# A change to a kernel

A Trainium2 kernel in raw Bass. Each change is traced through the code before it is run; then its result is given, and at the end why.

## The inputs

From the reference program:

~~~python
D_MODEL = 1024
BATCH = 1
SEQ = 512
DEPTH = 2
GRID_W = 64
D_MIX = D_MODEL
ATTN_WIDTH = D_MIX // 2
SSD_WIDTH = D_MIX - ATTN_WIDTH
HEAD_DIM = 64
N_Q_HEADS = ATTN_WIDTH // HEAD_DIM
N_KV_HEADS = 2
KV_WIDTH = N_KV_HEADS * HEAD_DIM
Q_BLOCK = 128
ROPE_THETA = 10000.0
ROPE_AXIS_DIM = HEAD_DIM // 2
SSD_HEAD_DIM = 64
SSD_HEADS = SSD_WIDTH // SSD_HEAD_DIM
SSD_GROUPS = 2
D_STATE = 128
D_CONV = 5
CONV_PAD = D_CONV // 2
CHUNK = 128
CONV_CH = SSD_WIDTH + 2 * SSD_GROUPS * D_STATE
DT_MIN = 0.001
DT_MAX = 0.1
D_IN_PROJ = ATTN_WIDTH + 2 * KV_WIDTH + SSD_WIDTH + CONV_CH + 2 * SSD_HEADS
D_FF = -(-8 * D_MODEL // (3 * 256)) * 256
EPS = 1e-6
SWA_Q_HEADS = 8
SWA_KV_HEADS = 2
WINDOW = 128
BLOCK = 128
DIFF_HEADS = 4
DIFF_QK_DIM = 64
DIFF_V_DIM = 2 * DIFF_QK_DIM
D_FF_2 = ((8 * D_MODEL // 3 + 127) // 128) * 128
CONV_WIDTH = 3
NEG = -1e30
SWA_Q = SWA_Q_HEADS * HEAD_DIM
SWA_KV = SWA_KV_HEADS * HEAD_DIM
DIFF_Q = DIFF_HEADS * 2 * DIFF_QK_DIM
def setup_inputs(seed=0):
    out = dict(first_inputs(seed))
    for name, value in second_inputs(seed + 1).items():
        if name != "x":
            out[name + "_2"] = value
    return out
def setup_inputs(seed=0):
    import zlib
    import numpy as np
    out = dict(_drawn_inputs(seed))
    spreads = {}
    factors = {'q_norm_w': 8.0,
     'k_norm_w': 8.0,
     'norm_ffn_w': 2.749,
     'g_attn_2': 2.987,
     'qn_a_2': 8.0,
     'kn_a_2': 8.0,
     'sink_2': 8.0,
     'qn_b_2': 7.747,
     'kn_b_2': 8.0,
     'lk2_2': 4.905,
     'subln_2': 3.865,
     'g_ffn_2': 3.123,
     'conv_b_2': 4.474}
    for name, (base, spread) in spreads.items():
        noise = np.random.default_rng([zlib.crc32(name.encode()), seed]).standard_normal(out[name].shape)
        drawn = base * np.exp(spread * noise) if base else spread * noise
        out[name] = __import__('jax').numpy.asarray(drawn.astype(out[name].dtype))
    for name, factor in factors.items():
        out[name] = (out[name] * factor).astype(out[name].dtype)
    return out
~~~

## The kernel

This version passes the check below. Parts that the changes do not touch are left out, as marked.

~~~python
from contextlib import ExitStack
import numpy as np
import concourse.bass as bass
from concourse import mybir
F32 = mybir.dt.float32
F32R = mybir.dt.float32r
BF16 = mybir.dt.bfloat16
ALU = mybir.AluOpType
ACT = mybir.ActivationFunctionType
AX = mybir.AxisListType
P = 128
D_MODEL, SEQ, LAYERS = 1024, 512, 2
KT = D_MODEL // P
TB = SEQ // P
HD = 64
# ... lines 16 to 18 left out
COLS = 256
GW = KT * COLS
QUARTERS = D_MODEL // COLS
IN_A, IN_B = 10, 9
# ... lines 23 to 52 left out
def build(nc, weights, params_a, params_b, consts, x_in, x_out):
    with ExitStack() as ctx:
# ... lines 55 to 82 left out
        neg_max = sb("neg_max", [P, 32])
# ... lines 84 to 97 left out
        h_mix_hi, h_mix_lo = mix["h_mix_hi"], mix["h_mix_lo"]
# ... lines 99 to 126 left out
        with ExitStack() as stage:
            B = overlay(stage, "space_b_early",
# ... lines 129 to 134 left out
            for n, shape, dt in (("b_va", [P, TB, 128], F32), ("b_vb", [P, TB, 512], F32),
                                 ("b_kd_hi", [P, 2, SEQ], F32R), ("b_kd_lo", [P, 2, SEQ], F32R)):
                B[n] = stage.enter_context(nc.sbuf_tensor(n, shape, dt))
# ... lines 138 to 151 left out
        banks = ctx.enter_context(nc.psum_tensor("bank", [P, 8, 512], F32))
        bank = [banks[:, j, :] for j in range(8)]
        def both_banks(pair, width):
            return banks[:, pair[0]:pair[1] + 1, 0:width]
# ... lines 156 to 183 left out
        t_done = sem("t_done")
        t_hi_done = sem("t_hi_done")
        t_free = sem("t_free")
        s_done, max_done, e_done, pt_done, o_done = (
            sem(n) for n in ("s_done", "max_done", "e_done", "pt_done", "o_done"))
# ... lines 189 to 192 left out
        ds_done, dmax_done, de_done, dw_done, dpt_done, dptc, do_done, do_free = (
            sem(n) for n in ("ds_done", "dmax_done", "de_done", "dw_done", "dpt_done", "dptc", "do_done", "do_free"))
# ... lines 195 to 207 left out
        d_done, sc_done, dec_ready, ym_done, yi_done, y_taken = (
            sem(n) for n in ("d_done", "sc_done", "dec_ready", "ym_done", "yi_done", "y_taken"))
# ... lines 210 to 261 left out
        def _(act):
# ... lines 263 to 268 left out
            def split_half(g, part):
                s = g % 2
                act.wait_ge(w_in[s], 16 * (g // 2))
                act.wait_ge(bank_done, 2 * (g - 2) + 2)
                cols = slice(part * GW // 2, (part + 1) * GW // 2)
                nc.scalar.activation(w_hi[s][:, cols], w_raw[s][:, cols], ACT.Copy)
                if part == 1:
                    act.drain().then_inc(w_hi_done, 1)
# ... lines 277 to 343 left out
            def tile_hi(count, base, dst, scale=None):
                act.wait_ge(t_done, base + count + 1)
                kw = {} if scale is None else {"scale": scale}
                nc.scalar.activation(dst, bank[turn_bank(base, count)][:, :], ACT.Identity, **kw).then_inc(t_hi_done, 1)
            def pair_exp(lay, i, par_, width, probs):
                act.wait_ge(max_done, 32 * lay + 2 * i + par_ + 1)
                if i >= 2:
                    act.wait_ge(pt_done, 32 * lay + 2 * (i - 2) + par_ + 1)
                c = 2 * i + par_
                nc.scalar.activation(probs[i % 2][par_][:, 0:width], bank[S_BANKS[i % 2][par_]][:, 0:width], ACT.Exp,
                                     bias=neg_max[:, c:c + 1], accum_out=denom[:, c:c + 1]).then_inc(e_done, 1)
            def pair_copy(lay, u, width, pts):
                act.wait_ge(pt_done, 32 * lay + 2 * u + 1)
                if u >= 2:
                    act.wait_ge(o_done, 32 * lay + 2 * (u - 2) + 2)
                nc.scalar.activation(pts[u % 2][0][:, 0:width], bank[PT_BANKS[0]][:, 0:width], ACT.Copy).then_inc(ptc[0], 1)
            def factors_copy(lay, t, r_sb):
                act.wait_ge(r_done, 4 * lay + t + 1)
                nc.scalar.activation(r_sb[:, :], bank[3][:, :], ACT.Copy).then_inc(r_taken, 1)
            def out_hi(lay, t, on, hi):
                act.wait_ge(o_free, 4 * lay + t + 1)
                nc.scalar.activation(hi[:, :, t * P:(t + 1) * P], on[:, :].rearrange("p (j q) -> p j q", q=P),
                                     ACT.Identity).then_inc(o_hi_done, 1)
# ... lines 367 to 390 left out
            def evict_pair(g, half, dst, func=ACT.Copy, squares=None, free_at=None):
                act.wait_ge(bank_done, done_with(g + 1, half))
                for t in (2 * half, 2 * half + 1):
                    j = pair_bank(g, t)
                    last = nc.scalar.activation(dst(t), bank[j][:, :], func, scale=rstd[:, t:t + 1])
                    if squares is not None:
                        if free_at is not None:
                            act.wait_ge(rope_ready, free_at + 5)
                        last = nc.scalar.activation(squares[:, t, 0:512], bank[j][:, :], ACT.Square, scale=rstd[:, t:t + 1])
                        act.drain().then_inc(hsq_done, 1)
                    last.then_inc(bank_free[j], 1)
                act.drain().then_inc(qk_raw, 1)
# ... lines 403 to 412 left out
            for lay in range(LAYERS):
# ... lines 414 to 429 left out
                def turned_hi(m):
                    tile_hi(m, 10 * lay, h_mix_hi[:, m, :])
# ... lines 432 to 460 left out
                nc.scalar.activation(tiny[:, 0:16], par[:, A_ALOG:A_ALOG + 16], ACT.Exp).then_inc(dt_s, 1)
# ... lines 462 to 473 left out
                def prefix_decays():
                    act.wait_ge(pfx_done, lay + 1)
                    nc.scalar.activation(A["a_pfx"][:, :], bank[4][:, 0:192], ACT.Exp).then_inc(pfx_ready, 1)
# ... lines 477 to 509 left out
                for m in range(4):
                    turned_hi(m)
                evict_z(0)
                conv_act(7)
                def decay(u):
                    w, d = divmod(u, 2)
# ... lines 516 to 522 stand in the diff
                        act.wait_ge(m_ready, 8 * lay + 2 * (c - 1))
                    at = 256 * (c % 2)
# ... lines 525 to 540 left out
                    act.drain().then_inc(yn_done, 1)
                def late_silu():
# ... lines 543 to 557 stand in the diff
                    if i >= 5 and i % 4 == 1:
                        factors_copy(lay, (i - 5) // 4, A["a_r"])
# ... lines 560 to 563 left out
                    if i >= 7 and i % 4 == 3:
                        out_hi(lay, (i - 7) // 4, A["a_on"], A["a_ot_hi"])
# ... lines 566 to 587 left out
            for l in range(LAYERS):
# ... lines 589 to 592 left out
                nc.scalar.activation(lam[:, 2:4], lam[:, 0:2], ACT.Exp).then_inc(lam_out, 1)
                split_hi(g0 + 2)
                act.wait_ge(rstd_ready, 2 * lay + 1)
                for half in range(2):
                    evict_pair(g0, half, lambda t: B["b_qa"][:, t, :], squares=B["b_squares"])
# ... lines 598 to 601 left out
                def turned_hi(m):
                    hi = B["b_kd_hi"][:, m, :] if m < 2 else h_mix_hi[:, m - 2, :] if m < 10 else B["b_kt_hi"][:, m - 10, :]
                    tile_hi(m, tb, hi)
                for at, name, squares, free_at in ((3, "b_qb", B["b_squares2"], None), (5, "b_kb", B["b_squares"], 13 * l + 8)):
                    split_hi(g0 + at + 2)
                    for half in range(2):
                        evict_pair(g0 + at, half, lambda t: B[name][:, t, :], squares=squares, free_at=free_at)
# ... lines 609 to 632 stand in the diff
                        act.wait_ge(dpt_done, 16 * l + i - 1)
# ... lines 634 to 639 stand in the diff
                        act.wait_ge(do_done, 16 * l + u - 1)
                    nc.scalar.activation(pts[0][u % 2][:, :], bank[(7, 0)[u % 2]][:, :], ACT.Copy).then_inc(dptc, 1)
                def diff_squares(t):
                    act.wait_ge(do_free, 4 * l + t + 1)
                    for h in range(4):
                        nc.scalar.activation(sq[0][:, h * P:(h + 1) * P], B["b_dm"][:, t, h * P:(h + 1) * P], ACT.Square,
# ... lines 646 to 656 stand in the diff
                for m in range(4):
                    tile_hi(14 + m, tb, h_mix_hi[:, 4 + m, :], mix_scale[:, 4 + m:5 + m])
                for g in range(QUARTERS):
                    after_out(lay, g0 + IN_B + g, 2 * g)
                feed_forward(lay, True)
        @block.vector
        def _(dve):
            def split_lo(g):
                s = g % 2
                cols = slice(0, width_of(g))
# ... lines 667 to 711 left out
            def tables(par, dst, kinds, rope0, axes):
# ... lines 713 to 715 left out
                for n, (wcol, factor) in enumerate(kinds):
# ... lines 717 to 719 left out
                    for a in range(axes):
# ... lines 721 to 726 left out
            def rope_stat(squares_at, t, H, col, squares):
                dve.wait_ge(hsq_done, squares_at)
                nc.vector.tensor_reduce(ssq[:, t, col:col + H], squares[:, t, 0:H * HD].rearrange("p (h d) -> p h d", d=HD), AX.X, ALU.add)
                dve.drain()
# ... lines 731 to 736 stand in the diff
                at = 0
                for raw, heads, kind, dsts in pieces:
                    x = raw.rearrange("p (h d) -> p h d", d=HD)
                    m = m1[:, at * HD:(at + heads) * HD].rearrange("p (h d) -> p h d", d=HD)
                    nc.vector.tensor_tensor(m, x, table[:, 2 * kind, t, :].unsqueeze(1).to_broadcast([P, heads, HD]), ALU.mult)
                    parts.append((x, m, heads, kind, dsts, at))
                    at += heads
                for x, m, heads, kind, dsts, at in parts:
                    s3 = sqs[:, at * HD:(at + heads) * HD].rearrange("p (h d) -> p h d", d=HD)
                    for a in range(axes):
                        for half in range(2):
                            to, of = (a * 2 + half) * e, (a * 2 + 1 - half) * e
# ... lines 749 to 754 stand in the diff
                dve.wait_ge(hrs_ready, count + 1)
                for x, m, heads, kind, dsts, at in parts:
                    r = head_rs[:, t, col + at:col + at + heads].unsqueeze(2).to_broadcast([P, heads, HD])
                    for d in dsts:
                        n = d.shape[-1] // HD
                        last = nc.vector.tensor_tensor(d.rearrange("p (h d) -> p h d", d=HD), m[:, 0:n, :], r[:, 0:n, :], ALU.mult)
                last.then_inc(rope_ready, 1)
            def tile_lo(count, base, hi, lo, scale=None):
                dve.wait_ge(t_hi_done, base + count + 1)
                src = bank[turn_bank(base, count)][:, :]
# ... lines 765 to 768 left out
            def pair_max(lay, i):
                for par_ in range(2):
                    c = 2 * i + par_
                    dve.wait_ge(s_done, 32 * lay + c + 1)
                    nc.vector.tensor_reduce(neg_max[:, c:c + 1], bank[S_BANKS[i % 2][par_]][:, :], AX.X, ALU.max,
                                            negate=True).then_inc(max_done, 1)
            def pair_copy(lay, u, width, pts):
                dve.wait_ge(pt_done, 32 * lay + 2 * u + 2)
                if u >= 2:
                    dve.wait_ge(o_done, 32 * lay + 2 * (u - 2) + 2)
                nc.vector.tensor_copy(pts[u % 2][1][:, 0:width], bank[PT_BANKS[1]][:, 0:width]).then_inc(ptc[1], 1)
# ... lines 780 to 783 left out
            def out_lo(lay, t, on, hi, lo):
                dve.wait_ge(o_hi_done, 4 * lay + t + 1)
                ts_ = slice(t * P, (t + 1) * P)
# ... lines 787 to 856 left out
            for lay in range(LAYERS):
# ... lines 858 to 862 left out
                tables(par, A["a_table"], [(A_QN, HD ** -0.5), (A_KN, 1.0)], C_ROPE, 2)
# ... lines 864 to 870 left out
                split_lo(g0 + 4)
# ... lines 872 to 880 stand in the diff
                    dve.drain()
# ... lines 882 to 896 left out
                def turned_lo(m):
                    tile_lo(m, 10 * lay, h_mix_hi[:, m, :], h_mix_lo[:, m, :])
# ... lines 899 to 941 left out
                rope_a(2)
# ... lines 943 to 950 left out
                conv_start(4)
# ... lines 952 to 962 stand in the diff
                for m in range(4):
                    turned_lo(m)
# ... lines 965 to 1031 left out
                def split_lo_quarter(g, n):
                    s, part = g % 2, n % 4
                    cols = slice(part * GW // 4, (part + 1) * GW // 4)
                    dve.wait_ge(w_hi_part, n + 1)
                    nc.vector.tensor_tensor(w_lo[s][:, cols], w_raw[s][:, cols], w_hi[s][:, cols].bitcast(F32), ALU.subtract)
                    if part == 3:
# ... lines 1038 to 1047 stand in the diff
                        nc.vector.reciprocal(recip[:, 8 * t:8 * t + 8], denom[:, 8 * t:8 * t + 8]).then_inc(recip_ready, 1)
                    if i < 16:
# ... lines 1050 to 1056 stand in the diff
                    if i == 18:
                        skip_operand(0)
# ... lines 1059 to 1067 left out
                for w in range(8):
                    c, v = divmod(w, 2)
# ... lines 1070 to 1103 left out
            for l in range(LAYERS):
# ... lines 1105 to 1110 left out
                nc.vector.tensor_reduce(lam[:, 0:2], tiny_wide(B)[:, 0:2 * HD].rearrange("p (j d) -> p j d", j=2), AX.X, ALU.add).then_inc(lam_in, 1)
# ... lines 1112 to 1123 left out
                def turned_lo(m):
                    hi, lo = ((B["b_kd_hi"][:, m, :], B["b_kd_lo"][:, m, :]) if m < 2
                              else (h_mix_hi[:, m - 2, :], h_mix_lo[:, m - 2, :]) if m < 10
                              else (B["b_kt_hi"][:, m - 10, :], B["b_kt_lo"][:, m - 10, :]))
                    tile_lo(m, tb, hi, lo)
                def rope_b(n, t):
                    col = (0, 10, 18)[n]
# ... lines 1131 to 1176 left out
                for m in range(2):
                    turned_lo(m)
                rope_b(2, 2)
                rope_b(2, 3)
                for m in range(2, 6):
                    turned_lo(m)
                base = 32 * lay
                def window_max(i):
                    for par_ in range(2):
                        c = 2 * i + par_
                        dve.wait_ge(s_done, base + c + 1)
                        nc.vector.tensor_reduce(neg_max[:, c:c + 1], bank[S_BANKS[i % 2][par_]][:, 0:window(i // 4)[1] * P + 1],
                                                AX.X, ALU.max, negate=True).then_inc(max_done, 1)
                def window_recip(t):
# ... lines 1191 to 1198 stand in the diff
                    if i < 16:
# ... lines 1200 to 1215 stand in the diff
                    dve.drain()
                    nc.vector.scalar_tensor_tensor(tiny[:, i:i + 1], recip[:, 2 * i + 1:2 * i + 2], lam[:, 5:6],
                                                   denom[:, 2 * i:2 * i + 1], ALU.mult, ALU.mult)
                    dve.drain()
                    p1, p2 = probs[i % 2][0][:, :], probs[i % 2][1][:, :]
# ... lines 1221 to 1232 left out
                def norm_diff(t):
                    dve.wait_ge(gn_rs, 8 + 4 * l + t + 1)
# ... lines 1235 to 1241 stand in the diff
                    if 1 <= i <= 16:
                        diff_coef(i - 1)
# ... lines 1244 to 1253 left out
                for m in range(4):
                    tile_lo(14 + m, tb, h_mix_hi[:, 4 + m, :], h_mix_lo[:, 4 + m, :], mix_scale[:, 4 + m:5 + m])
# ... lines 1256 to 1260 left out
                dve.wait_ge(w_ready, g0 + IN_B + 2)
# ... lines 1262 to 1267 left out
        def _(pool):
# ... lines 1269 to 1286 left out
            for lay in range(LAYERS):
# ... lines 1288 to 1323 left out
                def both_sides(w):
                    pool.wait_ge(dec_ready, 16 * lay + 2 * w + 2)
# ... lines 1326 to 1334 left out
            for l in range(LAYERS):
                lay = l + LAYERS
                norm(2 * lay)
                for n, col in enumerate((0, None, 10, 18)):
                    for t in range(TB):
                        if col is not None:
                            count = 8 + 13 * l + (0, 0, 5, 9)[n] + t
                            pool.wait_ge(hvar_ready, count + 1)
# ... lines 1343 to 1377 left out
        def _(pe):
            mm = nc.tensor.matmul
# ... lines 1380 to 1385 left out
            def open_bank(j, g):
                if uses(j, g) > 0:
                    pe.wait_ge(bank_free[j], uses(j, g))
            def token_half(g, half):
                s = g % 2
                open_bank(2 * s + half, g)
                for t in (2 * half, 2 * half + 1):
                    out = bank[2 * s + half][:, (t % 2) * COLS:(t % 2) * COLS + COLS]
                    for k in range(KT):
                        ts_, ws = slice(t * P, (t + 1) * P), slice(k * COLS, (k + 1) * COLS)
# ... lines 1396 to 1398 left out
            def pair_half(g, second, half, n=None, width=2 * COLS, ahead=None):
                s = (g + second) % 2
                for t in (2 * half, 2 * half + 1):
# ... lines 1402 to 1406 left out
                    for kk in range(4):
# ... lines 1408 to 1410 left out
                        ts_, ws = slice(t * P, (t + 1) * P), slice(kk * width, (kk + 1) * width)
# ... lines 1412 to 1414 left out
            def first_pair():
                for k in range(KT):
# ... lines 1417 to 1425 left out
                    for t in range(TB):
                        ts_, ws = slice(t * P, (t + 1) * P), slice(kk * 2 * COLS, (kk + 1) * 2 * COLS)
# ... lines 1428 to 1469 left out
            def pair_scores(lay, i, windows, q_of, k_of, masked):
                base = 32 * lay
                t, j = divmod(i, 4)
                k0, nb = window(t) if windows else (0, TB)
                if i >= 2:
                    pe.wait_ge(e_done, base + 2 * (i - 2) + 2)
                qs, ks = slice(t * P, (t + 1) * P), slice(k0 * P, (k0 + nb) * P)
                qh, ql = q_of(j)
                for n in range(3):
                    for par_ in range(2):
                        rows = slice(par_ * HD, (par_ + 1) * HD)
                        kh, kl = k_of((j // 2) ^ par_)
                        q_, k_ = ((qh, kh), (qh, kl), (ql, kh))[n]
                        last = mm(bank[S_BANKS[i % 2][par_]][:, 0:nb * P], q_[rows, qs], k_[rows, ks],
                                  start=(n == 0), stop=(n == 2 and not masked))
                        if n == 2 and not masked:
                            last.then_inc(s_done, 1)
                if masked:
                    for par_ in range(2):
                        rows = slice(par_ * HD, (par_ + 1) * HD)
                        head = B_SINK + 2 * j + par_
                        mm(bank[S_BANKS[i % 2][par_]][:, nb * P:nb * P + 1], par_b[rows, lay - LAYERS, head:head + 1].to_broadcast([HD, P]),
                           ident[rows, par_ * HD:par_ * HD + 1], start=False, stop=False)
                    for par_ in range(2):
                        outer = [b for b in range(nb) if k0 + b != t]
                        for b in outer:
# ... lines 1496 to 1512 stand in the diff
                            if u >= 1:
                                pe.wait_ge(ptc[par_], 16 * lay + u)
                            for b in range(nb):
                                last = nc.tensor.transpose(bank[PT_BANKS[par_]][:, b * P:(b + 1) * P],
                                                           probs[u % 2][par_][:, b * P:(b + 1) * P], ident)
                            last.then_inc(pt_done, 1)
                    if i >= 5 and i % 4 == 1:
# ... lines 1520 to 1523 left out
                        for j in range(4):
                            for par_ in range(2):
# ... lines 1526 to 1529 left out
                    if i >= 3:
# ... lines 1531 to 1535 left out
                        for par_ in range(2):
                            pe.wait_ge(ptc[par_], 16 * lay + u + 1)
# ... lines 1538 to 1545 left out
            def w_out(lay, g0, base, n, ot_hi, ot_lo, src, mixed, count, high_banks, rows_begun):
# ... lines 1547 to 1560 left out
                for g in (g0 + 1,) if rows_begun else (g0, g0 + 1):
# ... lines 1562 to 1564 left out
                    for half in range(2):
                        part(g, half, range(4))
                        if g == g0 + 1:
                            if half == 0:
                                pe.wait_ge(mixed, count)
# ... lines 1570 to 1608 left out
            for lay in range(LAYERS):
# ... lines 1610 to 1649 left out
                def turn_key(m):
                    turn(m, base, lambda t: A["a_kdup"][:, t, m * HD:m * HD + P])
                def turn_query(m):
                    turn(2 + m, base, lambda t: A["a_q"][:, t, m * P:(m + 1) * P])
                def query_rows(j):
                    return h_mix_hi[:, 2 + j, :], h_mix_lo[:, 2 + j, :]
                def key_rows(m):
                    return h_mix_hi[:, m, :], h_mix_lo[:, m, :]
# ... lines 1658 to 1663 stand in the diff
                        feature_half(g0 + 4 + g, half, h_mix_hi, h_mix_lo, KT)
                        if g == 2:
# ... lines 1666 to 1670 left out
                for second in range(2):
                    enter(g0 + 8 + second)
                    for half in range(2):
# ... lines 1674 to 1676 left out
                        elif half == 0:
# ... lines 1678 to 1681 left out
                            for m in range(2):
                                turn_key(m)
# ... lines 1684 to 1703 stand in the diff
                    mm(bank[j][:, :], A_UNITS[q][n][:, (u % 4) * P:(u % 4 + 1) * P], A_ROWS[q][:, :], start=False, stop=True).then_inc(d_done, 1)
                def scores(c):
                    if c >= 1:
                        pe.wait_ge(sm_ready, 4 * lay + c)
                    ls = slice(c * P, (c + 1) * P)
                    for g in range(2):
                        at = 256 * (c % 2) + g * P
                        last = mm(bank[1][:, at:at + P], A["a_bct"][:, g, ls], A["a_bct"][:, 2 + g, ls], start=True, stop=True)
# ... lines 1712 to 1739 left out
                def y_products(w):
                    c, g = divmod(w, 2)
                    pe.wait_ge(m_ready, 8 * lay + w + 1)
                    for h in range(4):
                        cols = slice((4 * g + h) * HD, (4 * g + h + 1) * HD)
                        last = mm(bank[Y_BANKS[c % 2]][:, cols], A[f"a_mx{w % 2}"][:, h * P:(h + 1) * P],
                                  A["a_x"][:, c, cols], start=False, stop=True, skip_group_check=True)
                    last.then_inc(ym_done, 1)
                def out_rows(half, k):
                    ws = slice(k * COLS + half * P, k * COLS + half * P + P)
                    three(bank[half][:, :], w_hi[0][:, ws], w_lo[0][:, ws], A["a_ot_hi"][:, k, :], A["a_ot_lo"][:, k, :], k == 0, False)
                def last_but_one():
                    exponents(0)
                def last():
                    exponents(1)
                    scores(0)
# ... lines 1756 to 1762 stand in the diff
                skip_term(0)
# ... lines 1764 to 1771 stand in the diff
                    if w == 1:
                        states(2, 0)
# ... lines 1774 to 1776 left out
                    if w in (2, 3, 5, 7):
                        carried((2, 3, 5, 7).index(w))
# ... lines 1779 to 1782 left out
                    if w == 2:
                        enter(g0 + IN_A)
# ... lines 1785 to 1795 stand in the diff
            for l in range(LAYERS):
                lay = l + LAYERS
# ... lines 1798 to 1812 left out
                kd_hi, kd_lo, kt_hi, kt_lo = B["b_kd_hi"], B["b_kd_lo"], B["b_kt_hi"], B["b_kt_lo"]
                def query_rows(j):
                    return h_mix_hi[:, j, :], h_mix_lo[:, j, :]
                def key_rows(m):
# ... lines 1817 to 1831 left out
                            turn(2 + m, base, lambda t: B["b_qa"][:, t, m * P:(m + 1) * P])
                    pair_half(g0 + 7, second, 1, ahead=first_scores if second == 1 else None)
# ... lines 1834 to 1842 stand in the diff
                    turn(6 + n, base, lambda t: src[:, t, m * P:(m + 1) * P])
                def turn_first_query():
                    open_bank(3, g0 + IN_B)
                    pe.wait_ge(rope_ready, ropes + 9)
                    turn_diff(0)
                def turn_last_query():
                    pe.wait_ge(r_taken, 4 * lay + 1)
                    turn_diff(3)
                def turn_first_key():
                    pe.wait_ge(rope_ready, ropes + 13)
                    turn_diff(4)
                def turn_second_key():
                    pe.wait_ge(r_taken, 4 * lay + 2)
                    turn_diff(5)
                def turn_last_key():
                    pe.wait_ge(r_taken, 4 * lay + 3)
# ... lines 1859 to 1886 stand in the diff
                        if u >= 2:
                            pe.wait_ge(dptc, 16 * l + u - 1)
                        for b in range(TB):
                            last = nc.tensor.transpose(bank[(7, 0)[u % 2]][:, b * P:(b + 1) * P],
                                                       probs[u % 2][0][:, b * P:(b + 1) * P], ident)
                        last.then_inc(dpt_done, 1)
                    if i >= 3:
                        u = i - 3
                        t, h = divmod(u, 4)
# ... lines 1896 to 1902 left out
                        for b in range(TB):
                            last = mm(bank[DO_BANKS[t % 2]][:, h * P:(h + 1) * P], pts[0][u % 2][:, b * P:(b + 1) * P],
                                      B["b_vb"][:, b, h * P:(h + 1) * P], start=(b == 0), stop=(b == TB - 1))
                        last.then_inc(do_done, 1)
                w_out(lay, g0 + IN_B, base, 14, B["b_ot_hi"], B["b_ot_lo"], B["b_dm"], mix_ready, l + 1, (do_free, 4 * l + 3), False)
                feed_forward(lay)
def width_of(g):
    return 4 * KVD if g in [FIRST[lay] + n for lay in range(LAYERS) for n in (2, 3)] else GW
# ... lines 1911 to 1923 stand in the diff
Y_BANKS = (7, 4)
def pair_tiles(tiles, name):
    return [[tiles[f"{name}{slot}{par_}"] for par_ in range(2)] for slot in range(2)]
def window(t):
    first = max(t - 1, 0)
    return first, min(t + 1, TB - 1) - first + 1
def _constants():
    i = np.arange(P)
    r, c = i[:, None], i[None, :]
    parts = [(r == c), (r <= c), (r > c), (r < c), (r >= c)]
    cols = [p.astype(np.float32) for p in parts]
# ... lines 1935 to 1957 left out
    for kind, w, cols, rows in parts:
# ... lines 1959 to 1964 left out
def _layer(w_in, plan, w_out, gate, upw, down):
    every = slice(None)
    parts = []
# ... lines 1968 to 1997 left out
        both = i["w_up_2"][l]
# ... lines 1999 to 2026 left out
~~~

## The check

Each version is built for the chip and then run in the instruction-level simulator with its race detector on. The run must end, and the outputs must be finite and agree with the reference within bounds. A version can fail by a data race, a semaphore race, a deadlock, NaN or inf, wrong values, a read of memory that it has not written, or a refusal by the build. The simulator fills memory that was never written with NaN and refuses most reads of bytes that still belong to an earlier tile.

## Change 1, to the kernel above

~~~diff
--- before.py
+++ after.py
@@ -516,7 +516,7 @@
                     act.wait_ge(d_done, 16 * lay + u + 1)
                     if w >= 2:
                         act.wait_ge(m_ready, 8 * lay + w - 1)
-                    nc.scalar.activation(A[f"a_e{w % 2}{d}"][:, :], bank[E_BANKS[u % 2]][:, :], ACT.Exp).then_inc(dec_ready, 1)
+                    nc.scalar.activation(A[f"a_e{w % 2}{d}"][:, :], bank[exponent_bank(u)][:, :], ACT.Exp).then_inc(dec_ready, 1)
                 def take_scores(c):
                     act.wait_ge(sc_done, 4 * lay + c + 1)
                     if c >= 2:
@@ -543,15 +543,19 @@
                     act.wait_ge(z_raw, lay + 1)
                     nc.scalar.activation(A["a_silu_z"][:, 2:4, :], A["a_silu_z"][:, 2:4, :], ACT.Silu).then_inc(z_done, 1)
                 probs, pts = pair_tiles(A, "a_p"), pair_tiles(A, "a_pt")
-                for i in range(20):
-                    if i == 1:
-                        for m in (4, 5):
-                            turned_hi(m)
+                pair_exp(lay, 0, 0, 512, probs)
+                pair_exp(lay, 0, 1, 512, probs)
+                pair_exp(lay, 1, 0, 512, probs)
+                pair_exp(lay, 1, 1, 512, probs)
+                turned_hi(4)
+                pair_copy(lay, 0, 512, pts)
+                turned_hi(5)
+                for i in range(2, 20):
                     if 4 <= i < 12:
                         split_quarter(lay, g0 + 9 + i // 4, i % 4)
                     if i < 16:
                         pair_exp(lay, i, 0, 512, probs)
-                    if 2 <= i < 18:
+                    if 3 <= i < 18:
                         pair_copy(lay, i - 2, 512, pts)
                     if i < 16:
                         pair_exp(lay, i, 1, 512, probs)
@@ -609,24 +613,8 @@
                     split_hi(g0 + at + 3)
                 for m in range(6):
                     turned_hi(m)
-                for half in range(2):
-                    evict_pair(g0 + 7, half, lambda t: B["b_vb"][:, t, :])
+                evict_pair(g0 + 7, 0, lambda t: B["b_vb"][:, t, :])
                 probs, pts = pair_tiles(B, "b_p"), pair_tiles(B, "b_pt")
-                for i in range(20):
-                    if i in (4, 5, 8, 9):
-                        split_half(g0 + IN_B + i // 8, i % 2)
-                    if i - 1 in TURN_STEPS:
-                        turned_hi(6 + TURN_STEPS.index(i - 1))
-                    if i < 16:
-                        pair_exp(lay, i, 0, window(i // 4)[1] * P + 1, probs)
-                    if 2 <= i < 18:
-                        pair_copy(lay, i - 2, window((i - 2) // 4)[1] * P, pts)
-                    if i < 16:
-                        pair_exp(lay, i, 1, window(i // 4)[1] * P + 1, probs)
-                    if i >= 5 and i % 4 == 1:
-                        factors_copy(lay, (i - 5) // 4, B["b_r"])
-                    if i >= 7 and i % 4 == 3:
-                        out_hi(lay, (i - 7) // 4, B["b_on"], B["b_ot_hi"])
                 def diff_exp(i, c):
                     act.wait_ge(dmax_done, 32 * l + 2 * i + c + 1)
                     if i >= 2 and c == 0:
@@ -634,6 +622,28 @@
                     n = 2 * i + c
                     nc.scalar.activation(probs[i % 2][c][:, :], bank[DS_BANKS[i % 2][c]][:, :], ACT.Exp,
                                          bias=neg_max[:, n:n + 1], accum_out=denom[:, n:n + 1]).then_inc(de_done, 1)
+                for par_ in range(2):
+                    pair_exp(lay, 0, par_, window(0)[1] * P + 1, probs)
+                evict_pair(g0 + 7, 1, lambda t: B["b_vb"][:, t, :])
+                pair_copy(lay, 0, window(0)[1] * P, pts)
+                for i in range(1, 20):
+                    if i in (4, 5, 8, 9):
+                        split_half(g0 + IN_B + i // 8, i % 2)
+                    if i - 1 in TURN_STEPS:
+                        turned_hi(6 + TURN_STEPS.index(i - 1))
+                    if i < 16:
+                        pair_exp(lay, i, 0, window(i // 4)[1] * P + 1, probs)
+                    if 3 <= i < 18:
+                        pair_copy(lay, i - 2, window((i - 2) // 4)[1] * P, pts)
+                    if i < 16:
+                        pair_exp(lay, i, 1, window(i // 4)[1] * P + 1, probs)
+                    if i >= 5 and i % 4 == 1:
+                        factors_copy(lay, (i - 5) // 4, B["b_r"])
+                    if i == 18:
+                        diff_exp(0, 0)
+                        diff_exp(0, 1)
+                    if i >= 7 and i % 4 == 3:
+                        out_hi(lay, (i - 7) // 4, B["b_on"], B["b_ot_hi"])
                 def diff_copy(u):
                     act.wait_ge(dpt_done, 16 * l + u + 1)
                     if u >= 2:
@@ -646,11 +656,11 @@
                                              accum_out=ssq[:, t, h:h + 1])
                     act.drain().then_inc(dsq_done, 1)
                 for i in range(20):
-                    if i < 16:
+                    if 1 <= i < 16:
                         diff_exp(i, 0)
                     if 2 <= i < 18:
                         diff_copy(i - 2)
-                    if i < 16:
+                    if 1 <= i < 16:
                         diff_exp(i, 1)
                     if i >= 7 and i % 4 == 3:
                         diff_squares((i - 7) // 4)
@@ -731,6 +741,8 @@
                 nc.vector.tensor_scalar(ssq[:, t, col:col + H], ssq[:, t, col:col + H], 1.0 / HD, EPS,
                                         ALU.mult, ALU.add).then_inc(hvar_ready, 1)
             def rope(count, t, H, col, sqs, m1, pieces, table, axes):
+                rope_finish(count, t, H, col, sqs, m1, rope_products(t, sqs, m1, pieces, table, axes))
+            def rope_products(t, sqs, m1, pieces, table, axes):
                 e = HD // axes // 2
                 dve.drain()
                 parts = []
@@ -749,6 +761,8 @@
                             nc.vector.tensor_tensor(s3[:, :, to:to + e], x[:, :, of:of + e],
                                                     table[:, 2 * kind + 1, t, to:to + e].unsqueeze(1).to_broadcast([P, heads, e]),
                                                     ALU.mult)
+                return parts
+            def rope_finish(count, t, H, col, sqs, m1, parts):
                 dve.drain()
                 nc.vector.tensor_tensor(m1[:, 0:H * HD], m1[:, 0:H * HD], sqs[:, 0:H * HD], ALU.add)
                 dve.drain()
@@ -872,9 +886,14 @@
                 def rope_a(t):
                     for n in ((0, 1) if t == 0 else (t + 1,) if t < 3 else ()):
                         rope_stat(8 * lay + 4 + n + 1, n, 10, 0, A["a_squares"])
-                    rope(4 * lay + t, t, 10, 0, A["a_sqs"], A["a_m1"],
-                         [(A["a_q"][:, t, :], 8, 0, [A["a_q"][:, t, :]]),
-                          (A["a_k"][:, t, :], 2, 1, [A["a_kdup"][:, t, 0:P], A["a_kdup"][:, t, P:P + HD]])], A["a_table"], 2)
+                    finish_a(t, products_a(t))
+                def products_a(t):
+                    return rope_products(t, A["a_sqs"], A["a_m1"],
+                                         [(A["a_q"][:, t, :], 8, 0, [A["a_q"][:, t, :]]),
+                                          (A["a_k"][:, t, :], 2, 1, [A["a_kdup"][:, t, 0:P], A["a_kdup"][:, t, P:P + HD]])],
+                                         A["a_table"], 2)
+                def finish_a(t, parts):
+                    rope_finish(4 * lay + t, t, 10, 0, A["a_sqs"], A["a_m1"], parts)
                 def conv_start(m):
                     g, half = g0 + 4 + m // 2, m % 2
                     j = 2 * (g % 2) + half
@@ -952,11 +971,12 @@
                 conv_taps(3)
                 split_lo(g0 + 8)
                 conv_start(5)
-                rope_a(3)
                 conv_taps(4)
                 conv_start(6)
+                last_tile = products_a(3)
                 conv_taps(5)
                 conv_start(7)
+                finish_a(3, last_tile)
                 split_lo(g0 + 9)
                 conv_taps(6)
                 conv_taps(7)
@@ -1038,10 +1058,12 @@
                         dve.drain().then_inc(w_ready, 1)
                 pts = pair_tiles(A, "a_pt")
                 pair_max(lay, 0)
+                pair_max(lay, 1)
                 take_gate()
-                for m in (4, 5):
-                    turned_lo(m)
-                for i in range(1, 19):
+                turned_lo(4)
+                pair_copy(lay, 0, 512, pts)
+                turned_lo(5)
+                for i in range(2, 19):
                     if i >= 5 and i % 4 == 1:
                         t = (i - 5) // 4
                         dve.wait_ge(e_done, 32 * lay + 8 * t + 8)
@@ -1050,7 +1072,7 @@
                         pair_max(lay, i)
                     if 5 <= i < 13:
                         split_lo_quarter(g0 + 10 + (i - 5) // 4, 8 * lay + i - 5)
-                    if 2 <= i < 18:
+                    if 3 <= i < 18:
                         pair_copy(lay, i - 2, 512, pts)
                     if i == 9:
                         state_coefs()
@@ -1191,8 +1213,13 @@
                     c = slice(8 * t, 8 * t + 8)
                     dve.wait_ge(e_done, base + 8 * t + 8)
                     nc.vector.reciprocal(recip[:, c], denom[:, c]).then_inc(recip_ready, 1)
+                def diff_max(i):
+                    dve.wait_ge(ds_done, 32 * l + 2 * i + 2)
+                    nc.vector.tensor_reduce(neg_max[:, 2 * i:2 * i + 2], both_banks(DS_BANKS[i % 2], 512),
+                                            AX.X, ALU.max, negate=True).then_inc(dmax_done, 2)
                 probs, pts = pair_tiles(B, "b_p"), pair_tiles(B, "b_pt")
                 window_max(0)
+                pair_copy(lay, 0, window(0)[1] * P, pts)
                 for i in range(1, 19):
                     if i >= 5 and i % 4 == 1:
                         window_recip((i - 5) // 4)
@@ -1200,16 +1227,14 @@
                         window_max(i)
                     if i - 1 in TURN_STEPS:
                         turned_lo(6 + TURN_STEPS.index(i - 1))
-                    if 2 <= i < 18:
+                    if 3 <= i < 18:
                         pair_copy(lay, i - 2, window((i - 2) // 4)[1] * P, pts)
+                    if i == 18:
+                        diff_max(0)
                     if i >= 6 and i % 4 == 2:
                         normalise(lay, (i - 6) // 4, B["b_r"], B["b_on"])
                     if i >= 8 and i % 4 == 0:
                         out_lo(lay, (i - 8) // 4, B["b_on"], B["b_ot_hi"], B["b_ot_lo"])
-                def diff_max(i):
-                    dve.wait_ge(ds_done, 32 * l + 2 * i + 2)
-                    nc.vector.tensor_reduce(neg_max[:, 2 * i:2 * i + 2], both_banks(DS_BANKS[i % 2], 512),
-                                            AX.X, ALU.max, negate=True).then_inc(dmax_done, 2)
                 def diff_coef(i):
                     dve.wait_ge(de_done, 32 * l + 2 * i + 2)
                     nc.vector.reciprocal(recip[:, 2 * i:2 * i + 2], denom[:, 2 * i:2 * i + 2])
@@ -1235,7 +1260,7 @@
                     d3 = B["b_dm"][:, t, :].rearrange("p (h d) -> p h d", d=P)
                     nc.vector.tensor_tensor(d3, d3, head_rs[:, t, 0:4].unsqueeze(2).to_broadcast([P, 4, P]), ALU.mult)
                 for i in range(20):
-                    if i < 16:
+                    if 1 <= i < 16:
                         diff_max(i)
                     if i == 0:
                         out_lo(lay, 3, B["b_on"], B["b_ot_hi"], B["b_ot_lo"])
@@ -1496,17 +1521,17 @@
                             last = mm(bank[S_BANKS[i % 2][par_]][:, b * P:(b + 1) * P], id_bf[:, :], mask_bf[:, k0 + b - t + 1, :],
                                       start=False, stop=(b == outer[-1]))
                         last.then_inc(s_done, 1)
-            def pair_attention(lay, windows, q_of, k_of, v_of, masked, probs, pts, between, behind):
+            def pair_attention(lay, windows, q_of, k_of, v_of, masked, probs, pts, between, behind, turn_step):
                 base = 32 * lay
                 def blocks(u):
                     return window(u // 4) if windows else (0, TB)
                 for i in range(19):
                     if i in between:
                         between[i]()
-                    if 1 <= i < 16:
+                    if (1 if windows else 2) <= i < 16:
                         pair_scores(lay, i, windows, q_of, k_of, masked)
-                    if 2 <= i < 18:
-                        u = i - 2
+                    if i in turn_step:
+                        u = turn_step.index(i)
                         nb = blocks(u)[1]
                         for par_ in range(2):
                             pe.wait_ge(e_done, base + 2 * u + par_ + 1)
@@ -1658,6 +1683,9 @@
                 def first_scores():
                     pe.wait_ge(t_free, base + 4)
                     pair_scores(lay, 0, False, query_rows, key_rows, False)
+                    open_bank(0, g0 + 10)
+                    open_bank(1, g0 + 10)
+                    pair_scores(lay, 1, False, query_rows, key_rows, False)
                 for g in range(4):
                     enter(g0 + 4 + g)
                     for half in range(2):
@@ -1684,20 +1712,19 @@
                             for m in range(2):
                                 turn_query(m)
                 turn_query(2)
-                turn_query(3)
-                def second_scores():
-                    open_bank(0, g0 + 10)
-                    open_bank(1, g0 + 10)
+                def first_turns():
+                    open_bank(2, g0 + 10)
+                def turn_last_query():
+                    open_bank(3, g0 + 10)
+                    turn_query(3)
                 def third_scores():
                     pe.wait_ge(t_free, base + 5)
-                    open_bank(2, g0 + 10)
-                    open_bank(3, g0 + 10)
                 def fourth_scores():
                     pe.wait_ge(t_free, base + 6)
                 def exponents(u):
-                    j = E_BANKS[u % 2]
-                    if u >= 2:
-                        pe.wait_ge(dec_ready, 16 * lay + u - 1)
+                    j = exponent_bank(u)
+                    if u >= 3:
+                        pe.wait_ge(dec_ready, 16 * lay + (u - 2 if u < 5 else u - 1))
                     q, n = u // 8, (u // 4) % 2
                     pe.wait_ge(rank_ready, 6 * lay + (2, 3, 5, 6)[u // 4])
                     mm(bank[j][:, :], id_bf[:, :], mask_bf[:, 2 * (u % 2), :].unsqueeze(1).to_broadcast([P, 4, P]), start=True, stop=False)
@@ -1756,7 +1783,9 @@
                 pair_attention(lay, False, query_rows, key_rows,
                                lambda g, b: A["a_v"][:, b, g * HD:(g + 1) * HD], False,
                                pair_tiles(A, "a_p"), pair_tiles(A, "a_pt"),
-                               {1: second_scores, 2: third_scores, 3: fourth_scores, 17: last_but_one, 18: last}, {})
+                               {1: first_turns, 2: third_scores, 3: fourth_scores, 17: last_but_one, 18: last}, {1: turn_last_query},
+                               [1, 2] + list(range(4, 18)))
+                exponents(2)
                 pe.wait_ge(r_taken, 4 * lay + 4)
                 states(0, 0)
                 states(0, 1)
@@ -1764,8 +1793,9 @@
                 for w in range(8):
                     c, v = divmod(w, 2)
                     if w < 7:
-                        exponents(2 * w + 2)
                         exponents(2 * w + 3)
+                    if w < 6:
+                        exponents(2 * w + 4)
                     if w == 0:
                         states(1, 0)
                         states(1, 1)
@@ -1785,11 +1815,12 @@
                         pe.wait_ge(o_ready, 4 * lay + 4)
                     if 2 <= w < 6:
                         out_rows(0, w - 2)
-                    if w >= 6:
+                    if w == 6:
                         pe.wait_ge(sm_ready, 4 * lay + 4)
-                        out_rows(1, 2 * w - 12)
-                        out_rows(1, 2 * w - 11)
+                        out_rows(1, 0)
                     y_products(w)
+                for k in range(1, 4):
+                    out_rows(1, k)
                 pe.wait_ge(dec_ready, 16 * lay + 16)
                 w_out(lay, g0 + IN_A, base, 6, A["a_ot_hi"], A["a_ot_lo"], A["a_silu_z"], yn_done, 4 * lay + 4, (yi_free, 4 * lay + 4), True)
                 feed_forward(lay)
@@ -1834,9 +1865,9 @@
                 def second_scores():
                     for j in range(2):
                         open_bank(j, g0 + IN_B)
+                    open_bank(2, g0 + IN_B)
                 def third_scores():
                     pe.wait_ge(qk_raw, 10 + 10 * l + 4)
-                    open_bank(2, g0 + IN_B)
                 def turn_diff(n):
                     m = n % 4
                     src = B[("b_qb", "b_kb")[n // 4]]
@@ -1859,28 +1890,31 @@
                     turn_diff(7)
                 def turned(n):
                     pe.wait_ge(t_free, base + 6 + n)
+                def diff_scores(i):
+                    t, h = divmod(i, 4)
+                    if i >= 2:
+                        pe.wait_ge(de_done, 32 * l + 2 * (i - 2) + 2)
+                    ts_ = slice(t * P, (t + 1) * P)
+                    for n, (qt, kt) in enumerate(((h_mix_hi, kt_hi), (h_mix_hi, kt_lo), (h_mix_lo, kt_hi))):
+                        for c in range(2):
+                            rows = slice(c * HD, (c + 1) * HD)
+                            last = mm(bank[DS_BANKS[i % 2][c]][:, :], qt[rows, 4 + h, ts_], kt[rows, h, :],
+                                      start=(n == 0), stop=(n == 2))
+                            if n == 2:
+                                last.then_inc(ds_done, 1)
                 pair_attention(lay, True, query_rows, key_rows,
                                lambda g, b: B["b_va"][:, b, g * HD:(g + 1) * HD], True,
                                pair_tiles(B, "b_p"), pair_tiles(B, "b_pt"),
                                {1: second_scores, 2: third_scores, 5: lambda: turned(3), 9: lambda: turned(5),
                                 13: lambda: turned(7), 17: lambda: turned(8)},
                                {1: turn_first_query, 2: lambda: turn_diff(1), 3: lambda: turn_diff(2), 6: turn_last_query,
-                                7: turn_first_key, 10: turn_second_key, 11: lambda: turn_diff(6), 14: turn_last_key})
+                                7: turn_first_key, 10: turn_second_key, 11: lambda: turn_diff(6), 14: turn_last_key, 17: lambda: diff_scores(0)},
+                               [1] + list(range(3, 18)))
                 pe.wait_ge(qk_raw, 10 + 10 * (l + 1))
                 probs, pts = pair_tiles(B, "b_p"), pair_tiles(B, "b_pt")
                 for i in range(19):
-                    if i < 16:
-                        t, h = divmod(i, 4)
-                        if i >= 2:
-                            pe.wait_ge(de_done, 32 * l + 2 * (i - 2) + 2)
-                        ts_ = slice(t * P, (t + 1) * P)
-                        for n, (qt, kt) in enumerate(((h_mix_hi, kt_hi), (h_mix_hi, kt_lo), (h_mix_lo, kt_hi))):
-                            for c in range(2):
-                                rows = slice(c * HD, (c + 1) * HD)
-                                last = mm(bank[DS_BANKS[i % 2][c]][:, :], qt[rows, 4 + h, ts_], kt[rows, h, :],
-                                          start=(n == 0), stop=(n == 2))
-                                if n == 2:
-                                    last.then_inc(ds_done, 1)
+                    if 1 <= i < 16:
+                        diff_scores(i)
                     if 2 <= i < 18:
                         u = i - 2
                         pe.wait_ge(dw_done, 16 * l + u + 1)
@@ -1911,13 +1945,15 @@
 TURN_STEPS = (1, 2, 3, 6, 7, 10, 11, 14)
 def turn_bank(base, count):
     return (TURN_A if base < 20 else TURN_B)[count]
+def exponent_bank(u):
+    return 0 if u == 2 else E_BANKS[u % 2 if u < 2 else (u - 3) % 2]
 def tiny_wide(B):
     return B["b_m1"]
 S_BANKS = ((5, 6), (0, 1))
 DS_BANKS = ((5, 6), (1, 2))
 PT_BANKS = (7, 2)
 DO_BANKS = (3, 4)
-TURN_A = (5, 6, 7, 4, 7, 4, 5, 6, 5, 6)
+TURN_A = (5, 6, 7, 4, 4, 3, 5, 6, 5, 6)
 TURN_B = (5, 6, 7, 4, 5, 6) + (3,) * 8 + (5, 6, 5, 6)
 E_BANKS = (5, 6)
 ST_BANKS = (3, 2)
~~~

### Trace

1. The hunks in order, by what they touch.
 - ACT `decay` reads `exponent_bank(u)`.
 - ACT A attention: exps 0 and 1, then `turned_hi(4)`, `pair_copy` 0, `turned_hi(5)`; loop from 2.
 - ACT B: half 1 of `evict_pair(g0 + 7)` after exp 0; copy 0 early; `diff_exp(0, *)` at i=18.
 - DVE: `rope` split in two; in A the finish of tile 3 moves behind `conv_start(7)`.
 - DVE A: `pair_max(1)` and copy 0 early. DVE B: copy 0 early, `diff_max(0)` at i=18.
 - PE: `turn_step` lists, scores 1 inside `first_scores`, new openings of banks 0 to 3, exponents pipelined one further through bank 0, `out_rows(1, k)` spread, `diff_scores(0)` at 17.
 - `TURN_A[4:6]` goes from (7, 4) to (4, 3).

2. Exponent banks. u=0, 1, 2 give banks 5, 6, 0; u=3 gives 5, u=4 gives 6, u=5 gives 5, u=15 gives 5. Waits: u=3 needs decay(0) out of bank 5, and `u - 2` = 1 gives that. u=4 needs decay(1): 2. u=5 follows u=3: `u - 1` = 4. u=6 follows u=4: 5. u=15 follows u=13: 14. The ACT side reads through the same function. All closed.

3. Exponent trips. `last_but_one` issues 0, `last` issues 1, then 2; w=0 issues 3, 4; w=5 issues 13, 14; w=6 issues 15. That is sixteen, in order, so `d_done` counts match `u + 1`.

4. Bank 0 for u=2. Its previous contents are scores i=15, read by exp 15; the transposes of u=15 wait `e_done` base+31 and base+32 at i=17. The next writer is `out_rows(0, 0)` at w=2, after `exponents(7)` waited for `dec_ready` 6, which covers decay(2). Closed.

5. Can the deeper pipeline hang? At w, `exponents(2w+4)` waits `dec_ready` 2w+3, so decay(2w+2), whose group is w+1. That decay waits `m_ready` 8·lay + w for w+1 >= 2. `y_products(w-1)` already waited for `m_ready` w, so this semaphore closes. ACT could still stand before that decay on something of PE trip w; the ACT loop calling `decay` is left out, so the possibility stays open without evidence for it.

6. `out_rows`. Half 1: k=0 at w=6 after `sm_ready` 4·lay+4, k=1..3 after the loop. Start only at k=0, bank 1 has no other writer in between, since `scores` of all chunks are consumed by that wait. Four products as before.

7. A turns. Count 4 now goes to bank 4, whose last contents are count 3. `first_scores` waits `t_free` base+4, and runs within the pair halves before `turn_query(2)`, judged from the B form `ahead=first_scores`. Count 5 goes to bank 3 after `open_bank(3, g0 + 10)`. Bank 7 is then free for the transposes of u=0, count 2 being covered by the same wait; bank 2 is opened by `first_turns`. `fourth_scores` waits base+6 at i=3, ahead of the factors in bank 3 at i=5.

8. Scores 1 early. They read query row 1 (count 3) and keys 0, 1: covered by base+4. `open_bank` 0 and 1 need eviction of the pair. ACT runs `evict_z(0)` before the exps. DVE runs `pair_max(1)` before `take_gate`. Would `take_gate` be what frees 0 or 1? Then a cycle would exist. The body is left out, but `late_silu` waits `z_raw` and treats tiles 2:4, which fits `take_gate` with tiles 2 and 3, while tiles 0 and 1 belong to `evict_z(0)`. The openings of 0, 1 first and 2, 3 later fit bank = tile. No cycle shown.

9. A handshakes. PE i=1: transposes u=0 after `e_done` 2, then query 3. ACT: exps 0, 1, hi 4, copy 0 (`pt_done` 1), hi 5. DVE: max 0, 1, gate, lo 4, copy 0 (`pt_done` 2), lo 5. PE i=2 waits `t_free` base+5, given by lo 4, then scores 2, then u=1 with `ptc` 1. Each wait has its producer earlier. `turn_step` maps 4 to u=2 and 17 to u=15; copies for i>=3 supply u=1..15.

10. `probs` slot 1 in A can now be written before query 3 is turned, and `a_pt` slot 0 too. Overlap with `a_q` would be a race; the overlay layout is left out, so nothing printed shows it.

11. Rope split. `parts` carries x, m, heads and dsts; `rope_finish` uses H, col, m1, sqs, all passed, and begins with `dve.drain()`. Between products and finish stand `conv_taps(5)` and `conv_start(7)`; whether they use `a_m1` or `a_sqs` is left out. The convolution halves on PE come before the turns that need tile 3, so the delay does not stop `conv_start(7)`.

12. B start. PE i=1: opens 0, 1, 2, scores 1, transposes u=0 on banks 7 and 2. ACT: exp 0, evict half 1 (frees the remaining pair banks), copy 0, then exp 1. DVE: max 0, copy 0, max 1. Exp 0 precedes the eviction and needs only scores 0; no cycle. `[1] + range(3, 18)` gives u=1 at 3 and u=15 at 17.

13. `diff_scores(0)` at 17. Banks 5 and 6 held scores 14; transposes u=14 at i=16 waited their `e_done`. Between at 17 waits `t_free` base+14, so all diff turns are finished. `diff_max(0)` overwrites `neg_max` 0:2, long consumed. `diff_exp(0)` writes `probs[0]`; the transposes of u=14 precede the matmuls that raise `ds_done`, and matmuls complete in program order by the Trainium skill (TensorE page). `denom` 0:2 was read by `window_recip(0)` before DVE reached 18.

14. End of B: DVE 18 runs `diff_max(0)` then `normalise` 3, which needs PE i=18; PE i=18 needs `ptc` of u=15, issued at i=17 on both engines. ACT 18 waits only for `dmax_done`. The later loops skip i=0 on all three engines, so counts `2 * i + 2` hold. `diff_scores(1)` takes banks 1 and 2 after `ptc` and `e_done` of 15.

15. Weighing. No printed line breaks. The riskiest access is the exponent reuse of banks 5 and 6, closed by the `u < 5` split of the wait; the unprinted ACT order around `decay` and the scratch tiles of the convolution leave some doubt. The forecast is a pass.

Verdict before the run: it passes the check (chance of passing: 72 in 100).

### Result

The version passed the check. It also gave the right result on a Trainium2 chip.

## Why change 1 passed

A near version failed with a data race:

~~~text
PsumBankConflict: PSUM bank conflict (core 0): PE WRITE(bank) and the earlier Activation READ(bank) both use PSUM bank 7, partitions 0-31, and nothing orders them: the earlier instruction is Activation instruction #99 and engine PE is only synchronized with Activation instructions through #95.
Prior Instruction I-666 : ACT Activation wait:S[t_done]>=5 out=[dt.float32r@h_mix_hi_set+2048:[[4096, 128], [1, 512]]] in=[dt.float32@bank_set+3584:[[4096, 128], [1, 512]], 0, 1, 0] func=ActivationFunctionType.Identity  update:S[t_hi_done]++1
[cut]
~~~

From that version to this one:

~~~diff
--- before.py
+++ after.py
@@ -548,7 +548,7 @@
                 pair_exp(lay, 1, 0, 512, probs)
                 pair_exp(lay, 1, 1, 512, probs)
-                for m in (4, 5):
-                    turned_hi(m)
+                turned_hi(4)
                 pair_copy(lay, 0, 512, pts)
+                turned_hi(5)
                 for i in range(2, 20):
                     if 4 <= i < 12:
@@ -1061,7 +1061,7 @@
                 pair_max(lay, 1)
                 take_gate()
+                turned_lo(4)
                 pair_copy(lay, 0, 512, pts)
-                for m in (4, 5):
-                    turned_lo(m)
+                turned_lo(5)
                 for i in range(2, 19):
                     if i >= 5 and i % 4 == 1:
@@ -1713,10 +1713,11 @@
                                 turn_query(m)
                 turn_query(2)
-                turn_query(3)
                 def first_turns():
                     open_bank(2, g0 + 10)
+                def turn_last_query():
+                    open_bank(3, g0 + 10)
+                    turn_query(3)
                 def third_scores():
                     pe.wait_ge(t_free, base + 5)
-                    open_bank(3, g0 + 10)
                 def fourth_scores():
                     pe.wait_ge(t_free, base + 6)
@@ -1783,5 +1784,5 @@
                                lambda g, b: A["a_v"][:, b, g * HD:(g + 1) * HD], False,
                                pair_tiles(A, "a_p"), pair_tiles(A, "a_pt"),
-                               {1: first_turns, 2: third_scores, 3: fourth_scores, 17: last_but_one, 18: last}, {},
+                               {1: first_turns, 2: third_scores, 3: fourth_scores, 17: last_but_one, 18: last}, {1: turn_last_query},
                                [1, 2] + list(range(4, 18)))
                 exponents(2)
@@ -1953,5 +1954,5 @@
 PT_BANKS = (7, 2)
 DO_BANKS = (3, 4)
-TURN_A = (5, 6, 7, 4, 7, 4, 5, 6, 5, 6)
+TURN_A = (5, 6, 7, 4, 4, 3, 5, 6, 5, 6)
 TURN_B = (5, 6, 7, 4, 5, 6) + (3,) * 8 + (5, 6, 5, 6)
 E_BANKS = (5, 6)
~~~

The easiest break was bank 7. `PT_BANKS = (7, 2)` puts the first transposes of u=0 there. They now run at PE i=1, waiting only for `e_done` base+1 for that half; `ptc` applies from u=1.

ACT issues exps 0 and 1 before `turned_hi(4)`, so `e_done` says nothing about that read. The change to `TURN_A = (5, 6, 7, 4, 4, 3, 5, 6, 5, 6)` keeps it right. Count 4 sits in bank 4 and count 5 in bank 3, behind `open_bank(3, g0 + 10)`. Bank 7 then holds only count 2, covered by `pe.wait_ge(t_free, base + 4)` in `first_scores`.

The near version had count 4 in bank 7. Its message names an ACT read at `bank_set+3584` (7 × 512), with `t_done` >= 5 and output `+2048` (4 × 512), which is `turned_hi(4)` of layer 0. PE was ordered with ACT only through #95. Four exps stand directly before #99, so #95 is likely exp 0 of the first half. The PE writer is not named; it is likely the transpose for u=0.

The rule comes from the message: two engines on one bank and the same partitions must be ordered. The skill's PSUM page states the hazard too, by bank and quadrant.

The trace in hindsight. The forecast was right. Step 7 decided it: bank 7 is free for u=0 because count 4 moved to bank 4 and base+4 covers count 2. Step 15 ranked the exponent banks as riskiest, while the near run broke on bank 7.

Step 5 is false at w=0: "`exponents(2w+4)` waits `dec_ready` 2w+3". `exponents(4)` waits for 2, hence decay(1); the formula holds for w=1 to 5.

Step 5 (ACT loop), step 7 (place of `first_scores`), step 8 (`take_gate`), step 10 (overlay) and step 11 (convolution scratch) rested on left-out lines or a guess. The simulator pass settles these doubts for the simulator: no deadlock and no reported race. The chip run shows only a right result there.

To carry over. When transposes are moved earlier on PE, list for each target bank the last reader on each other engine, and check that the semaphore PE waits on is raised by that read, by a later compute instruction or drain of that engine, or by another engine after a wait that covers that read. An exp issued before the read does not cover it.
